# A change to a kernel

A Trainium2 kernel in Tile. Each change is traced through the code before it is run; then its result is given, and at the end why.

## The inputs

From the reference program:

~~~python
D_MODEL = 1024
BATCH = 1
SEQ = 256
DEPTH = 2
HEAD_DIM = 64
Q_BLOCK = 128
GLA_HEADS = 4
GLA_DK = 64
GLA_DV = 128
GLA_GATE_RANK = 16
GLA_GATE_TAU = 16.0
GLA_CHUNK = 64
DSA_HEADS = 8
IDX_HEADS = 8
IDX_DIM = 64
DSA_TOPK_MAX = 256
FOX_HEADS = 8
FORGET_BIAS_MEAN = 2.0
DIL_HEADS = 8
DIL_PATTERNS = ((128, 1), (512, 4), (2048, 16))
REL_BUCKETS = 32
REL_MAX_DIST = 2048
REL_HEADS = 8
D_FF = 2816
N_EXPERTS = 8
TOP_K = 2
D_FF_EXPERT = 3584
ALPHA = (2 * DEPTH) ** 0.25
BETA = (8 * DEPTH) ** -0.25
LN_EPS = 1e-5
AB_SPLITS = (GLA_HEADS * GLA_DK, GLA_HEADS * GLA_DK, GLA_HEADS * GLA_DV, GLA_HEADS * GLA_DV, GLA_GATE_RANK,
             DSA_HEADS * HEAD_DIM, DSA_HEADS * HEAD_DIM, DSA_HEADS * HEAD_DIM,
             IDX_HEADS * IDX_DIM, IDX_DIM, IDX_HEADS)
CD_SPLITS = (FOX_HEADS * HEAD_DIM, FOX_HEADS * HEAD_DIM, FOX_HEADS * HEAD_DIM, FOX_HEADS,
             DIL_HEADS * HEAD_DIM, DIL_HEADS * HEAD_DIM, DIL_HEADS * HEAD_DIM)
W_AB = sum(AB_SPLITS)
def setup_inputs(seed=0):
    out = dict(first_inputs(seed))
    for name, value in second_inputs(seed + 1).items():
        if name != "x":
            out[name + "_2"] = value
    return out
def setup_inputs(seed=0):
    import zlib
    import numpy as np
    out = dict(_drawn_inputs(seed))
    spreads = {}
    factors = {'b_gate_a': 4.054,
     'g_norm_a': 8.0,
     'b_forget': 33.664,
     'mix_norm_g_2': 5.167,
     'conv_b_2': 9.813,
     'conv_ln_g_2': 18.81,
     'conv_ln_b_2': 19.562,
     'ffn_norm_g_2': 3.972,
     'final_norm_g_2': 7.738}
    for name, (base, spread) in spreads.items():
        noise = np.random.default_rng([zlib.crc32(name.encode()), seed]).standard_normal(out[name].shape)
        drawn = base * np.exp(spread * noise) if base else spread * noise
        out[name] = jnp.asarray(drawn.astype(out[name].dtype))
    for name, factor in factors.items():
        out[name] = (out[name] * factor).astype(out[name].dtype)
    return out
~~~

## The kernel

This version passes the check below. Parts that the changes do not touch are left out, as marked.

~~~python
import math
from contextlib import ExitStack
import numpy as np
import concourse.bass as bass
import concourse.tile as tile
from concourse import mybir
from concourse._compat import with_exitstack
F32 = mybir.dt.float32
F32R = mybir.dt.float32r
BF16 = mybir.dt.bfloat16
I32 = mybir.dt.int32
U32 = mybir.dt.uint32
AF = mybir.ActivationFunctionType
ALU = mybir.AluOpType
AX = mybir.AxisListType
P = 128
D = 1024
T = 256
NEG = -1e30
ALPHA = 4.0 ** 0.25
FF = 2816
FFE = 3584
NE = 8
R_RAW = 3
N_SPLIT = 3
NATIVE2 = (0, 1, 4, 5, 6, 7)
class Buffers:
    def __init__(self):
        self.pools = []
    def add(self, pool, tag, n, until, since=0):
        self.pools.append((pool, tag, n, until, [(since, -1)] * n))
    def pick(self, i, done):
        free = [p for p in self.pools if i < p[3] and done(p[4][-p[2]][1])]
        if not free:
            return None
        pool, tag, _, _, used = min(free, key=lambda p: p[4][-p[2]][0])
        used.append((i, i))
        return pool, tag
class Stream:
    def __init__(self, tc, raw_pool, pool, blocks, n_raw=R_RAW, n_split=N_SPLIT, native=()):
# ... lines 41 to 46 left out
        self.n_raw = self.n_used = 0
        self.first = False
        self.limit = len(blocks)
        self.after = ()
        self.load_after = None
        self.before = {}
    def more(self, blocks, *pools, late=False):
        for pool, tag, n in pools:
            self.raw_bufs.add(pool, tag, n, self.n_used + blocks, self.n_raw if late else 0)
    def wider(self, blocks, pool, n, late=False):
        self.split_bufs.add(pool, None, n, self.n_used + blocks, self.n_used + len(self.ready) if late else 0)
    def _load(self, pool, tag):
        self.before.pop(self.n_raw, lambda: None)()
        raw = pool.tile([P, 2048], F32, tag=tag, name="wraw")
        with self.tc.issue_after(self.load_after.ins) if self.load_after else ExitStack():
            for c in self._parts(self.n_raw):
                self.nc.sync.dma_start(raw[:, c], self.blocks[self.n_raw][:, c])
        self.n_raw += 1
        self.raws.append(raw)
    def _parts(self, i):
        return [slice(0, 2048)] if i else [slice(0, 1024), slice(1024, 2048)]
    def _split(self, pool):
# ... lines 69 to 71 left out
        wh = pool.tile([P, 2048], F32R, tag="wh", name="wh")
        wl = pool.tile([P, 2048], F32R, tag="wl", name="wl")
# ... lines 74 to 80 left out
    def resume(self, after=(), n=None):
        self.after = after
        self.limit = len(self.blocks)
        if n is not None:
            self.limit = self.n_used + n
            self._fill()
    def take(self):
        if self.first:
            with self.tc.high_priority():
                self._fill()
        else:
            self._fill()
        self.n_used += 1
        return self.ready.pop(0)
# ... lines 95 to 112 left out
def tile_model(ctx, tc, io, out):
    nc = tc.nc
    cp = ctx.enter_context(tc.tile_pool(name="cp", bufs=1))
    xp = ctx.enter_context(tc.tile_pool(name="xp", bufs=6))
    rawp = ctx.enter_context(tc.tile_pool(name="rawp", bufs=R_RAW))
    wp = ctx.enter_context(tc.tile_pool(name="wp", bufs=N_SPLIT))
    sp = ctx.enter_context(tc.tile_pool(name="sp", bufs=4))
    ps = ctx.enter_context(tc.tile_pool(name="ps", bufs=1, space=bass.MemoryType.PSUM))
    def ffn_order(w1, w3, w2, n, lag=1):
        r = []
        for j in range(n):
            r += [w1[j], w3[j]]
            if j >= lag:
                r.append(w2[j - lag])
        return r + [w2[j] for j in range(n - lag, n)]
    NF, NM = FF // 256, FFE // 512
# ... lines 129 to 140 left out
    NW = len(moe_order)
# ... lines 142 to 149 left out
    def bank(group, name):
        i = groups[group][turns[group] % len(groups[group])]
        turns[group] += 1
        return ps.tile([P, 512], F32, tag="bank%d" % i, name=name)
    def mmt(name="mm"):
        return bank("mm", name)
    def mm(o, l, r, start, stop):
        nc.tensor.matmul(o, l, r, start=start, stop=stop, skip_group_check=True)
    def mm3(o, lh, ll, rh, rl, start, stop):
        mm(o, lh, rh, start, False)
        mm(o, lh, rl, False, False)
        mm(o, ll, rh, False, stop)
    def split_to(oh, ol, src):
        high = nc.scalar.activation(oh, src, AF.Copy)
        return high, nc.vector.tensor_tensor(ol, src, oh.bitcast(F32), op=ALU.subtract)
    def tok(tt):
        return slice(tt * P, (tt + 1) * P)
    def half(nh):
        return slice(nh * 512, (nh + 1) * 512)
    pows = []
    def load_small(t, ap):
        with tc.issue_after(pows[-1].ins) if pows else ExitStack():
            nc.gpsimd.dma_start(t, ap)
    def load_const(pool, name):
        ap = io[name]
        t = pool.tile(list(ap.shape), F32, tag=name, name=name, bufs=1)
        load_small(t, ap)
        return t
    def bcast(pool, ap, name):
        t = pool.tile([P, D], F32, tag=name, name=name, bufs=1)
        load_small(t, ap.partition_broadcast(P))
        return t
    def ln_params(pool, gi):
        return bcast(pool, io["ln_g"][gi], "lng"), bcast(pool, io["ln_b"][gi], "lnb")
    def transpose_tile(src, group, use):
        for kk in range(2):
            pt = bank(group, "ptr")
            for j in range(4):
                nc.tensor.transpose(pt[:, tok(j)], src[:, tok(kk * 4 + j)], ident)
            done = use(kk, pt.rearrange("p (j t) -> p j t", j=4))
        return done
    def parts_of(xT, tt, full=None):
        def split(kk, v):
            ks = slice(kk * 4, kk * 4 + 4)
            return split_to(xT[0][:, ks, tok(tt)], xT[1][:, ks, tok(tt)], v)
        vs = []
        def copy_first(kk, v):
            vs.append(v)
            nc.scalar.activation(full[:, kk * 4:kk * 4 + 4, tok(tt)], v, AF.Copy)
            if kk == 1:
                split(0, vs[0])
                return split(1, v)
        return split if full is None else copy_first
    def new_xT():
        h = xp.tile([P, 8, T], F32R, tag="b8", name="xTh")
        l = xp.tile([P, 8, T], F32R, tag="b8", name="xTl")
        return h, l
    def new_oT():
        h = xp.tile([P, 8, T], F32R, tag="b8", name="oTh")
        l = xp.tile([P, 8, T], F32R, tag="b8", name="oTl")
        return h, l
    def take8():
        return [w if w is None else w.rearrange("p (k n) -> p k n", k=8) for w in ws.take()]
    def take2():
        return [w.rearrange("p (k n) -> p k n", k=2) for w in ws.take()]
    def proj_cols(xT, full=None, group="mm"):
        wh, wl = take8()
        o = bank(group, "pc")
        for ct in range(2):
            for k in range(8):
                oc = o[:, ct * 256:(ct + 1) * 256]
                if wl is None:
                    mm(oc, wh[:, k, tok(ct)], full[:, k, :], k == 0, k == 7)
                else:
                    mm3(oc, wh[:, k, tok(ct)], wl[:, k, tok(ct)], xT[0][:, k, :], xT[1][:, k, :], k == 0, k == 7)
        return o.rearrange("p (c t) -> p c t", c=2)
    def proj_tok(xT, n=1, group="mm"):
        w_ = [take8() for _ in range(n)]
        o_ = [bank(group, "pt") for _ in range(n)]
        for tt in range(2):
            for (wh, wl), o in zip(w_, o_):
                for k in range(8):
                    mm3(o[:, tt * 256:(tt + 1) * 256], xT[0][:, k, tok(tt)], xT[1][:, k, tok(tt)],
                        wh[:, k, :], wl[:, k, :], k == 0, k == 7)
        o_ = [o.rearrange("p (c t) -> p c t", c=2) for o in o_]
        return o_ if n > 1 else o_[0]
    def proj_small(pool, xT, w, name):
# ... lines 237 to 240 left out
        s_ = pool.tile([8, T], F32, tag="psm", name="psm", bufs=1)
        nc.vector.tensor_copy(s_, o[:8, :T])
        def turn():
            r = mmt(name)[:, :16].rearrange("p (t h) -> p t h", t=2)
            for tt in range(2):
                nc.tensor.transpose(r[:, tt, :], s_[:, tok(tt)], ident[:8, :8])
            return r
        return turn
    def out_mms(acc, oT, w, k0, tt, first, last):
        for nh in range(2):
            for kk in range(2):
                mm3(acc[nh], oT[0][:, k0 + kk, tok(tt)], oT[1][:, k0 + kk, tok(tt)],
                    w[0][:, kk, half(nh)], w[1][:, kk, half(nh)], first and kk == 0, last and kk == 1)
    def new_acc(t):
        return [bank("acc%d" % t, "acc%d" % nh) for nh in range(2)]
    def rstd_of(var, eps, scale=1.0, n=1, parts=None):
        if parts is not None:
            var = sp.tile([P, 1], F32, tag="rs_v", name="rs_v")
            nc.gpsimd.tensor_tensor(var, parts[:, 0:1], parts[:, 1:2], op=ALU.add)
        v = sp.tile([P, n], F32, tag="rs_a%d" % n, name="rs_a")
        nc.gpsimd.tensor_scalar(v, var, scale, eps, op0=ALU.mult, op1=ALU.add)
        r = sp.tile([P, n], F32, tag="rs_b%d" % n, name="rs_b")
        pows.append(nc.gpsimd.tensor_tensor(r, v, mhalf[:, :n], op=ALU.pow))
        return r
    def residual_ln(pool, x, acc, params, xn, tt, use, n_r=2):
        with tc.high_priority():
            return _residual_ln(pool, x, acc, params, xn, tt, use, n_r)
    def _residual_ln(pool, x, acc, params, xn, tt, use, n_r):
        g, b = params
        r = pool.tile([P, D], F32, tag="r", name="r", bufs=n_r)
        s2 = sp.tile([P, 2], F32, tag="s2", name="s2")
        for nh in range(2):
            nc.vector.scalar_tensor_tensor(r[:, half(nh)], x[:, tt, half(nh)], ALPHA, acc[nh],
                                           op0=ALU.mult, op1=ALU.add, accum_out=s2[:, nh:nh + 1])
        nmu = sp.tile([P, 1], F32, tag="nmu", name="nmu")
        nc.vector.scalar_tensor_tensor(nmu, s2[:, 0:1], s2[:, 1:2], mrow, op0=ALU.add, op1=ALU.mult)
        ss = sp.tile([P, 1], F32, tag="ss", name="ss")
        squared = nc.scalar.activation(xn[:, tt], r, AF.Square, bias=nmu, scale=1.0, accum_out=ss)
        rs = rstd_of(ss, 1e-5, 1.0 / D)
        for nh in range(2):
# ... lines 281 to 286 left out
    def rms_tile(h, g, o):
        ss = sp.tile([P, 2], F32, tag="s2", name="ss")
        for nh in range(2):
            nc.scalar.activation(o[:, half(nh)], h[:, half(nh)], AF.Square, accum_out=ss[:, nh:nh + 1])
        rs = rstd_of(None, 1e-6, 1.0 / D, parts=ss)
        for nh in range(2):
            c = half(nh)
            nc.vector.scalar_tensor_tensor(o[:, c], h[:, c], rs, g[:, c], op0=ALU.mult, op1=ALU.mult)
    def ffn(fp, fr, fw, xT, n, finish):
        accs = [new_acc(0), new_acc(1)]
        ws.more(3 * n, (fr, "wraw", 4), late=True)
        ws.wider(3 * n, fw, 1, True)
        ws.first = False
        def gate(shape, h1, h3):
            s1 = fp.tile(shape, F32, tag="s1", name="s1")
            nc.scalar.activation(s1, h1, AF.Silu)
            a = fp.tile(shape, F32, tag="a", name="a")
            nc.vector.tensor_tensor(a, s1, h3, op=ALU.mult)
            return a
        def parts(a):
            ah = fp.tile([P, 2, T], F32R, tag="ah", name="ah")
            al = fp.tile([P, 2, T], F32R, tag="al", name="al")
            split_to(ah, al, a)
            return ah, al
        a = gate([P, 2, 256], *proj_tok(xT, 2))
        for j in range(1, n):
            h1 = proj_cols(xT)
            if j == 1:
                pt = mmt("pa")
                for ft in range(2):
                    for tt in range(2):
                        nc.tensor.transpose(pt[:, tok(ft * 2 + tt)], a[:, tt, tok(ft)], ident)
                aT = parts(pt.rearrange("p (f t) -> p f t", f=2))
            nxt = parts(gate([P, 2, T], h1, proj_cols(xT)))
            w = take2()
            if j < n - 1:
                for tt in range(2):
                    out_mms(accs[tt], aT, w, 0, tt, j == 1, False)
                aT = nxt
        w1 = take2()
        for tt in range(2):
            out_mms(accs[tt], aT, w, 0, tt, False, False)
            out_mms(accs[tt], nxt, w1, 0, tt, False, True)
            finish(tt, accs[tt])
    def make_rows(mk, oh, table, which):
        pb = mmt("pb")
        mm(pb[:8, :384], tabs[:, table, :], oh, True, True)
        sb = mk([8, 384], "sb")
        nc.vector.tensor_copy(sb, pb[:8, :384])
        scr = tc.dram_tile([8, 384], F32, name="scr%d" % which)
        load_small(scr, sb)
        rows = tc.dram_tile([P, 3072], F32, name="rows%d" % which)
        load_small(rows, scr.rearrange("h m -> (h m)").partition_broadcast(P))
        return rows
    def load_strip(pool, rows):
        st = pool.tile([P, 8, 256], F32, tag="strip", name="strip")
        src = bass.AP(tensor=rows.tensor, offset=rows.offset + 127, ap=[[3071, P], [384, 8], [1, 256]])
        load_small(st, src)
        return st
    def attention(mk, mkT, qT, kT, v, strip, extra, oT, k0, lg="lg", on_act=False):
        zs = {}
        def scores(tt, q):
            S = P * (tt + 1)
# ... lines 350 to 360 left out
            for j in range(2):
                z = mk([P, 2, 256], "z")
                mx = sp.tile([P, 2], F32, tag="mx", name="mx")
                nm = sp.tile([P, 2], F32, tag="nm", name="nm")
                sm = sp.tile([P, 2], F32, tag="sm", name="sm")
                rs = sp.tile([P, 2], F32, tag="rsm", name="rsm")
# ... lines 367 to 402 left out
    STEPS = ((0, 0), (0, 1), (1, 0), (1, 1))
    class Mix:
        def __init__(self, oT, finish):
            self.oT, self.finish = oT, finish
            self.w, self.acc = [], [None, None]
        def part(self, tt, i):
            if i == 0:
                self.acc[tt] = new_acc(tt)
            if i == len(self.w):
                self.w.append(take2())
            out_mms(self.acc[tt], self.oT, self.w[i], 2 * i, tt, i == 0, i == 3)
            if i == 3:
                self.finish(tt, self.acc[tt])
# ... lines 416 to 430 left out
    x = xp.tile([P, 2, D], F32, tag="b8", name="x0")
    ident = cp.tile([P, P], F32, tag="ident", name="ident")
    with tc.high_priority():
        nc.sync.dma_start(ident, io["c_ident"])
        for tt in range(2):
            ws.load_after = nc.sync.dma_start(x[:, tt], io["x"][tok(tt), :])
    mhalf = cp.tile([P, 4], F32, tag="mhalf", name="mhalf")
    nc.gpsimd.memset(mhalf, -0.5)
    mrow = cp.tile([P, 1], F32, tag="mrow", name="mrow")
    nc.gpsimd.memset(mrow, -1.0 / D)
    xT = new_xT()
    for tt in range(2):
        transpose_tile(x[:, tt], "mm", parts_of(xT, tt))
    tabs = load_const(cp, "tabs")
    cs = load_const(cp, "c_causal")
    nident = cp.tile([P, P], BF16, tag="nident", name="nident")
    nc.vector.tensor_scalar(nident, ident, NEG, None, op0=ALU.mult)
    with tc.tile_pool(name="l0", bufs=1) as lp:
        def t2(shape, name):
            return lp.tile(shape, F32, tag="t2", name=name, bufs=4)
        oT = new_oT()
        c01 = load_const(lp, "c_c01")
        sel = lp.tile([P, 2, 256], BF16, tag="sel", name="sel")
        qT = lp.tile([P, 4, T], F32, tag="qT", name="qT")
        kT = lp.tile([P, 4, T], F32, tag="kT", name="kT")
        vb = lp.tile([P, 2, 512], F32, tag="vb", name="vb")
        with tc.tile_pool(name="gla", bufs=1) as gp:
            def g2(shape, name):
                return gp.tile(shape, F32, tag="g2", name=name, bufs=4)
# ... lines 460 to 462 left out
            gnorm = gp.tile([P, P], F32, tag="gnorm", name="gnorm")
# ... lines 464 to 468 left out
            kiT = gp.tile([P, T], F32, tag="kiT", name="kiT")
            nc.scalar.activation(kiT, misc[:, 0, :], AF.Copy)
            gw = gp.tile([P, T], F32, tag="gw", name="gw")
# ... lines 472 to 474 left out
            qiT = gp.tile([P, 4, T], F32, tag="qiT", name="qiT")
# ... lines 476 to 478 left out
            wi = gp.tile([P, 2, 8], F32, tag="wi", name="wi")
# ... lines 480 to 485 left out
            for tt in range(2):
                S = P * (tt + 1)
                sc = gp.tile([P, 256], F32, tag="sc", name="sc", bufs=2)
# ... lines 489 to 504 left out
                for r in range(8):
                    m8 = sp.tile([P, 8], F32, tag="m8", name="m8")
# ... lines 507 to 519 left out
            va = gp.tile([P, 2, 512], F32, tag="va", name="va")
            for i in range(2):
                nc.scalar.activation(va[:, :, i * 256:(i + 1) * 256], proj_tok(xT), AF.Copy)
            sg = gp.tile([P, 2, 512], F32, tag="sg", name="sg")
# ... lines 524 to 528 left out
            for tt in range(2):
                QK = gp.tile([P, 2, 7, P], F32, tag="QK", name="QK")
                QX = gp.tile([P, 2, P], F32, tag="QX", name="QX", bufs=2)
                E2 = gp.tile([P, 2, 8, P], F32, tag="E2", name="E2")
# ... lines 533 to 579 left out
            for tt in range(2):
# ... lines 581 to 586 left out
                ss = sp.tile([P, 4], F32, tag="ssg", name="ssg")
# ... lines 588 to 602 left out
        with tc.tile_pool(name="t0", bufs=1) as tp, tc.tile_pool(name="t0w", bufs=2) as wo:
            lnp = ln_params(tp, 0)
            oh = tp.tile([33, 2, 384], F32, tag="oh", name="oh")
            nc.gpsimd.dma_start(oh, io["c_oh"][:, 1:3, :])
            ws.wider(6, wo, 2)
            xn = xp.tile([P, 2, D], F32, tag="b8", name="xn")
            xT2 = new_xT()
            scores, values = attention(t2, lambda sh, n: tp.tile(sh, F32, tag=n, name=n, bufs=2), qT, kT, vb,
                                       lambda h: strip[:, h, :], lambda h, tt: (nident, sel[:, tt, :P * (tt + 1)]), oT, 4)
            mix = Mix(oT, lambda tt, acc: residual_ln(tp, x, acc, lnp, xn, tt, parts_of(xT2, tt), 1))
            for i in range(2):
                scores(0, i)
                nc.scalar.activation(vb[:, :, i * 256:(i + 1) * 256], proj_tok(xT, group="pj"), AF.Copy)
            values(0, 0)
            mix.part(0, 0)
# ... lines 618 to 620 left out
            scores(1, 1)
            ws.first = False
            mix.part(0, 2)
            values(1, 0)
# ... lines 625 to 631 left out
    with tc.tile_pool(name="f0", bufs=2) as fp, tc.tile_pool(name="f0r", bufs=4) as fr, tc.tile_pool(name="f0w", bufs=1) as fw:
        lnp = ln_params(fp, 1)
        xn = xp.tile([P, 2, D], F32, tag="b8", name="xn")
        xT2 = new_xT()
        ffn(fp, fr, fw, xT, NF, lambda tt, acc: residual_ln(fp, x, acc, lnp, xn, tt, parts_of(xT2, tt)))
        x, xT = xn, xT2
    def choose(tt, pr):
        lgt, m8, t8, wk, ex, off = [sp.tile([P, 8], F32, tag="r8" + n, name=n)
                                    for n in ("lgt", "m8", "t8", "wk", "ex", "off")]
        nm, dn, rd = [sp.tile([P, 1], F32, tag="r1" + n, name=n) for n in ("nm", "dn", "rd")]
        nc.gpsimd.memset(t8, 3e38)
        nc.vector.tensor_copy(lgt, pr)
        nc.vector.max(m8, lgt)
        nc.vector.tensor_copy(t8[:, 0:2], m8[:, 0:2])
        nc.vector.match_replace(wk, t8, lgt, -3e38)
        nc.vector.tensor_scalar(sel[:, tt, :], wk, -3e38, None, op0=ALU.is_equal)
        pq = bank("pj", "pq")[:, :8]
        if tt == 1:
            mm(pq, tri[:, 1, :], sel[:, 0, :], True, False)
        mm(pq, tri[:, 0, :], sel[:, tt, :], tt == 0, True)
        nc.vector.tensor_scalar(off, sel[:, tt, :], -1e4, 1e4, op0=ALU.mult, op1=ALU.add)
        nc.vector.tensor_tensor(pos[:, tt, :], pq, off, op=ALU.add)
        nc.vector.tensor_scalar(nm, m8[:, 0:1], -1.0, None, op0=ALU.mult)
        nc.scalar.activation(ex, lgt, AF.Exp, bias=nm, scale=1.0)
        nc.vector.tensor_tensor(ex, ex, sel[:, tt, :], op=ALU.mult)
        nc.vector.tensor_reduce(dn, ex, axis=AX.X, op=ALU.add)
        nc.vector.reciprocal(rd, dn)
        nc.vector.tensor_scalar(comb[:, tt, :], ex, rd, None, op0=ALU.mult)
    spans = ctx.enter_context(ExitStack())
    mp = spans.enter_context(tc.tile_pool(name="moe", bufs=1))
    wrr = load_const(mp, "w_r")
    tri = mp.tile([P, 2, P], BF16, tag="tri", name="tri")
    iota = load_const(mp, "c_iota")
    sel = mp.tile([P, 2, 8], BF16, tag="msel", name="msel")
    comb = mp.tile([P, 2, 8], F32, tag="comb", name="comb")
    pos = mp.tile([P, 2, 8], F32, tag="pos", name="pos")
    mr0 = spans.enter_context(tc.tile_pool(name="mr0", bufs=2))
    ws.more(16 + NW, (mr0, "wraw", 2))
    with tc.tile_pool(name="l1", bufs=1) as lp:
        def t2(shape, name):
            return lp.tile(shape, F32, tag="t2", name=name, bufs=6)
# ... lines 673 to 675 left out
        with tc.tile_pool(name="fox", bufs=1) as gp:
            cF = load_const(gp, "c_F")
            bf = gp.tile([P, 8], F32, tag="bf", name="bf")
            load_small(bf, io["b_forget"].partition_broadcast(P))
            c16 = load_const(gp, "c_16")
            trif = load_const(gp, "c_tri")
            nc.vector.tensor_copy(tri, trif)
            wfr = load_const(gp, "w_f")
            wfh = gp.tile([P, 8, 8], F32R, tag="wfh", name="wfh")
            wfl = gp.tile([P, 8, 8], F32R, tag="wfl", name="wfl")
            split_to(wfh, wfl, wfr)
            R16 = gp.tile([16, 256], F32, tag="R16", name="R16")
            L16 = gp.tile([16, 8, 256], F32, tag="L16", name="L16")
            def forget():
# ... lines 690 to 692 left out
                fb = gp.tile([P, 2, 8], F32, tag="fb", name="fb")
                nc.vector.tensor_tensor(fb, pf, bf[:, None, :].to_broadcast([P, 2, 8]), op=ALU.add)
                L = gp.tile([P, 2, 2, 16], F32, tag="L", name="L")
                nc.gpsimd.memset(L, 0.0)
                neg_log_sigmoid(lambda sh, n: gp.tile(sh, F32, tag=n, name=n), L[:, :, 0, 0:8], fb, [P, 2, 8])
# ... lines 698 to 709 left out
            qT = gp.tile([P, 4, T], F32, tag="qT", name="qT")
            kT = gp.tile([P, 4, T], F32, tag="kT", name="kT")
            v = gp.tile([P, 2, 512], F32, tag="v", name="v")
            qT2 = lp.tile([P, 4, T], F32, tag="qT", name="qT2")
            kT2 = lp.tile([P, 4, T], F32, tag="kT", name="kT2")
            v2 = lp.tile([P, 2, 512], F32, tag="v", name="v2")
            def cols(t, i, scale, group="mm"):
                nc.scalar.activation(t[:, 2 * i:2 * i + 2, :], proj_cols(xT, group=group), AF.Copy, scale=scale)
# ... lines 718 to 739 left out
        with tc.tile_pool(name="t1", bufs=1) as tp, tc.tile_pool(name="t1w", bufs=1) as wo:
            lnp = ln_params(tp, 2)
            ws.wider(4, wo, 1)
            xn = xp.tile([P, 2, D], F32, tag="b8", name="xn")
            scores, values = attention(t2, t2, qT2, kT2, v2, lambda h: strip[:, h, :], None, oT, 4)
            copied, logits, xTf = [], [], []
            def router(tt):
                pr = bank("ppt", "pr")[:, :8]
                def use(kk, v):
                    if tt == 0:
                        t = t2([P, 4, P], "xTf")
                    else:
                        if kk == 0:
                            xTf.append(tp.tile([P, 8, P], F32, tag="r", name="xTf", bufs=1))
# ... lines 754 to 761 left out
                return use
            def finish(tt, acc):
                if tt == 1:
                    transpose_tile(xn[:, 0], "acc0", router(0))
                normed.extend(residual_ln(tp, x, acc, lnp, xn, tt, router(1) if tt else None, 1))
# ... lines 767 to 775 left out
            values(0, 1)
            ws.first = False
            mix.part(0, 2)
            scores(1, 1)
# ... lines 780 to 785 left out
    with tc.tile_pool(name="moer", bufs=4) as mr, tc.tile_pool(name="moe2", bufs=2) as m2:
        ws.first = False
        ws.more(NW, (mr, "wraw", 4))
        ws.more(NW, (xp, "b8", 1), late=True)
        xh = xp.tile([P, 2, D], F32R, tag="b8", name="xh")
        xl_ = xp.tile([P, 2, D], F32R, tag="b8", name="xl")
        y = xp.tile([P, 2, D], F32, tag="b8", name="y")
        for tt in range(2):
            with tc.issue_after((copied[-1] if tt else normed[-2]).ins):
                nc.scalar.activation(xh[:, tt], x[:, tt], AF.Copy)
                nc.scalar.activation(y[:, tt], x[:, tt], AF.Copy, scale=ALPHA)
            with tc.issue_after(normed[-1].ins):
                done = nc.vector.tensor_tensor(xl_[:, tt], x[:, tt], xh[:, tt].bitcast(F32), op=ALU.subtract)
        with tc.high_priority(), tc.issue_after(done.ins):
            choose(1, logits[0])
        def gather(e, base):
            Pm = m2.tile([P, 2, P], F32R, tag="Pm", name="Pm", bufs=1)
            for tt in range(2):
                with tc.issue_after(done.ins) if e + base == 0 else ExitStack():
                    nc.vector.tensor_scalar(Pm[:, tt, :], iota, float(base), pos[:, tt, e:e + 1],
                                            op0=ALU.add, op1=ALU.is_equal)
            eT = (m2.tile([P, 8, P], F32R, tag="eTh", name="eTh"), m2.tile([P, 8, P], F32R, tag="eTl", name="eTl"))
            xg = []
            for nh in range(2):
                pgx = mmt("pgx")
                for tt in range(2):
                    mm(pgx, Pm[:, tt, :], xh[:, tt, half(nh)], tt == 0, False)
                    mm(pgx, Pm[:, tt, :], xl_[:, tt, half(nh)], False, tt == 1)
                xg.append(m2.tile([P, 512], F32, tag=("oeh", "oel")[nh], name="xg", bufs=1))
                nc.scalar.activation(xg[nh], pgx, AF.Copy)
            for nh in range(2):
                pgt = mmt("pgt")
                for j in range(4):
                    nc.tensor.transpose(pgt[:, tok(j)], xg[nh][:, tok(j)], ident)
                ks = slice(nh * 4, nh * 4 + 4)
                split_to(eT[0][:, ks, :], eT[1][:, ks, :], pgt.rearrange("p (j t) -> p j t", j=4))
            ppt = mmt("ppm")
            for tt in range(2):
                nc.tensor.transpose(ppt[:, tok(tt)], Pm.bitcast(F32)[:, tt, :], ident)
            PT = m2.tile([P, 2, P], F32R, tag="PT", name="PT")
            nc.vector.tensor_copy(PT, ppt[:, :T].rearrange("p (t s) -> p t s", t=2))
            return eT, PT
        def scatter(e, PT, acc):
            oh_ = m2.tile([P, 2, 512], F32R, tag="oeh", name="oeh", bufs=1)
            ol_ = m2.tile([P, 2, 512], F32R, tag="oel", name="oel", bufs=1)
            for nh in range(2):
                split_to(oh_[:, nh], ol_[:, nh], acc[nh])
            def add():
                for tt in range(2):
                    for nh in range(2):
                        py = mmt("py")
                        mm(py, PT[:, tt, :], oh_[:, nh], True, False)
                        mm(py, PT[:, tt, :], ol_[:, nh], False, True)
                        nc.vector.scalar_tensor_tensor(y[:, tt, half(nh)], py, comb[:, tt, e:e + 1],
                                                       y[:, tt, half(nh)], op0=ALU.mult, op1=ALU.add,
                                                       accum_out=ysum[:, tt, nh:nh + 1])
            return add
        ysum = mp.tile([P, 2, 2], F32, tag="ysum", name="ysum")
        cnti = mp.tile([P, 1], I32, tag="cnti", name="cnti")
        def count():
            pc = mmt("pcnt")[:, :8]
            mm(pc, tri[:, 1, :], sel[:, 0, :], True, False)
            mm(pc, tri[:, 1, :], sel[:, 1, :], False, True)
            cnt = mp.tile([P, 1], F32, tag="cnt", name="cnt")
            nc.vector.tensor_reduce(cnt, pc, axis=AX.X, op=ALU.max)
            nc.vector.tensor_copy(cnti, cnt)
        def experts(st, base):
            eTs, accs_, adds = {0: gather(0, base)}, {}, []
            def down(e, j, aT):
                if j == 0:
                    accs_[e] = new_acc(e % 2)
                for b in range(2):
                    wh, wl = [w.rearrange("p (k n) -> p k n", k=2) for w in st.take()]
                    for nh in range(2):
                        for kk in range(2):
                            mm3(accs_[e][nh], aT[0][:, 2 * b + kk, :], aT[1][:, 2 * b + kk, :],
                                wh[:, kk, half(nh)], wl[:, kk, half(nh)],
                                j == 0 and b == 0 and kk == 0, j == NM - 1 and b == 1 and kk == 1)
                if j == NM - 1:
                    with tc.high_priority():
                        adds.append(scatter(e, eTs.pop(e)[1], accs_.pop(e)))
            def up(eT, name):
                h = mmt(name)
                for kh in range(2):
                    wh, wl = [w.rearrange("p (k n) -> p k n", k=4) for w in st.take()]
                    for kk in range(4):
                        k = kh * 4 + kk
                        mm3(h, eT[0][:, k, :], eT[1][:, k, :], wh[:, kk, :], wl[:, kk, :], k == 0, k == 7)
                return h
            def turn(a):
                pt = mmt("mpt")
                for ft in range(4):
                    nc.tensor.transpose(pt[:, tok(ft)], a[:, tok(ft)], ident)
                ah = m2.tile([P, 4, P], F32R, tag="mah", name="mah", bufs=1)
                al = m2.tile([P, 4, P], F32R, tag="mal", name="mal", bufs=1)
                split_to(ah, al, pt.rearrange("p (f t) -> p f t", f=4))
                return ah, al
            gated = None
            for e in range(NE):
                for j in range(NM):
                    eT, _ = eTs[e]
                    h1 = up(eT, "hh")
                    if gated is not None:
                        aT = turn(gated[2])
                    s1 = m2.tile([P, 512], F32, tag="ms1", name="ms1", bufs=1)
                    nc.scalar.activation(s1, h1, AF.Silu)
                    h3 = up(eT, "hh")
                    nc.vector.tensor_tensor(s1, s1, h3, op=ALU.mult)
                    if adds:
                        adds.pop()()
                    if gated is not None:
                        down(gated[0], gated[1], aT)
                    if j == NM - 2 and e + 1 < NE:
                        eTs[e + 1] = gather(e + 1, base)
                    gated = (e, j, s1)
                    if base == 0 and e == 0 and j == 1:
                        count()
            down(gated[0], gated[1], turn(gated[2]))
            with tc.high_priority():
                adds.pop()()
        ws.after, ws.limit = normed[-2:], second
        lnp = []
        def load_lnp():
            lnp.append(xp.tile([P, 2, D], F32, tag="b8", name="lnp"))
            for i, n in enumerate(("ln_g", "ln_b")):
                nc.sync.dma_start(lnp[0][:, i], io[n][3].partition_broadcast(P))
        ws.before[second] = load_lnp
        experts(ws, 0)
        rv = nc.values_load(cnti[0:1, 0:1], min_val=0, max_val=256)
        with tc.If(rv > P):
            experts(Stream(tc, mr, wp, moe_order, 1, 1), P)
        mixg = m2.tile([P, D], F32, tag="eTh", name="mixg")
        nc.gpsimd.dma_start(mixg, io["mix_g"].partition_broadcast(P))
        x = xp.tile([P, 2, D], F32, tag="b8", name="x4")
        xT = new_xT()
        xTf = xp.tile([P, 8, T], F32, tag="b8", name="xTf")
        g, b = lnp[0][:, 0], lnp[0][:, 1]
        us = []
        with tc.high_priority():
            for tt in range(2):
                nmu = sp.tile([P, 1], F32, tag="nmu", name="nmu")
                nc.vector.scalar_tensor_tensor(nmu, ysum[:, tt, 0:1], ysum[:, tt, 1:2], mrow, op0=ALU.add, op1=ALU.mult)
                u = m2.tile([P, D], F32, tag=("oeh", "oel")[tt], name="u", bufs=1)
                ss = sp.tile([P, 2], F32, tag="ss2", name="ss")
                for nh in range(2):
                    c = half(nh)
                    nc.scalar.activation(u[:, c], y[:, tt, c], AF.Square, bias=nmu, accum_out=ss[:, nh:nh + 1])
                    nc.vector.scalar_tensor_tensor(x[:, tt, c], y[:, tt, c], nmu, g[:, c], op0=ALU.add, op1=ALU.mult)
                rs = rstd_of(None, 1e-5, 1.0 / D, parts=ss)
                for nh in range(2):
                    c = half(nh)
                    nc.vector.scalar_tensor_tensor(x[:, tt, c], x[:, tt, c], rs, b[:, c], op0=ALU.mult, op1=ALU.add)
                us.append(u)
            for tt, u in enumerate(us):
                rms_tile(x[:, tt], mixg, u)
                done = transpose_tile(u, "acc%d" % tt, parts_of(xT, tt, xTf))
        ws.resume(done)
    spans.close()
    with tc.tile_pool(name="s1", bufs=1) as lp:
        def t2(shape, name):
            return lp.tile(shape, F32, tag="t2", name=name, bufs=6)
# ... lines 947 to 949 left out
        c512 = lp.tile([P, P], F32, tag="c512", name="c512")
        nc.gpsimd.memset(c512, 1.0 / 512.0)
        ones = lp.tile([P, P], F32, tag="ones", name="ones")
        nc.gpsimd.memset(ones, 1.0)
        oT = new_oT()
        ug = lp.tile([P, 4, T], F32, tag="ug", name="ug")
        ga = lp.tile([P, 4, T], F32, tag="ga", name="ga")
        cv = lp.tile([P, 4, T], F32, tag="cv", name="cv")
# ... lines 958 to 962 left out
        qT = lp.tile([P, 4, T], F32, tag="qT", name="qT")
        kT = lp.tile([P, 4, T], F32, tag="kT", name="kT")
# ... lines 965 to 968 left out
        v = lp.tile([P, 2, 512], F32, tag="v", name="v")
        scores, values = attention(t2, t2, qT, kT, v, lambda h: strip[:, h, :], None, oT, 0, on_act=True)
        def conv(ct):
            nc.scalar.activation(cv[:, ct, :], ug[:, ct, :], AF.Identity, bias=cpar[:, 0, ct:ct + 1],
                                 scale=cw[:, ct, 30:31])
            for j in range(30):
                back = 30 - j
                nc.vector.scalar_tensor_tensor(cv[:, ct, back:], ug[:, ct, :T - back], cw[:, ct, j:j + 1],
                                               cv[:, ct, back:], op0=ALU.mult, op1=ALU.add)
# ... lines 978 to 984 left out
        with tc.tile_pool(name="t2", bufs=1) as tp, tc.tile_pool(name="t2w", bufs=1) as wo:
            ffng = bcast(tp, io["ffn_g"], "ffng")
            ws.wider(4, wo, 1)
            xn = xp.tile([P, 2, D], F32, tag="b8", name="h1")
            xT = new_xT()
            def finish(tt, acc):
                for nh in range(2):
                    nc.vector.tensor_tensor(xn[:, tt, half(nh)], x[:, tt, half(nh)], acc[nh], op=ALU.add)
                u = tp.tile([P, D], F32, tag="u", name="u", bufs=2)
                rms_tile(xn[:, tt], ffng, u)
                transpose_tile(u, "acc%d" % tt, parts_of(xT, tt))
# ... lines 996 to 1007 left out
            vr = sp.tile([P, 2], F32, tag="vr", name="vr")
# ... lines 1009 to 1011 left out
            dg = lp.tile([P, 2, P], F32, tag="dg", name="dg")
# ... lines 1013 to 1025 left out
    with tc.tile_pool(name="f2", bufs=2) as fp, tc.tile_pool(name="f2r", bufs=4) as fr, tc.tile_pool(name="f2w", bufs=1) as fw:
        fing = bcast(fp, io["fin_g"], "fing")
        o = xp.tile([P, 2, D], F32, tag="b8", name="o")
        def last(tt, acc):
            r = fp.tile([P, D], F32, tag="r", name="r")
            for nh in range(2):
                nc.vector.tensor_tensor(r[:, half(nh)], x[:, tt, half(nh)], acc[nh], op=ALU.add)
            rms_tile(r, fing, o[:, tt])
            for nh in range(2):
                (nc.sync, nc.scalar)[nh].dma_start(out[tok(tt), half(nh)], o[:, tt, half(nh)])
        ffn(fp, fr, fw, xT, NF, last)
def _buckets(max_dist, dist):
    f = np.float32
    d = np.maximum(dist, 1).astype(f)
    large = 16 + (np.log(d / f(16)) / f(math.log(max_dist / 16)) * f(16)).astype(np.int32)
    large = np.minimum(large, 31)
    return np.where(dist < 16, np.maximum(dist, 0), large)
def _constants():
# ... lines 1044 to 1050 left out
    E = np.zeros((P, 9, P), f)
    M = np.zeros((P, 8, P), f)
# ... lines 1053 to 1074 left out
    F = np.zeros((P, 384), f)
# ... lines 1076 to 1091 left out
def _kn(w):
    n = w.shape[1] // 256
    return np.ascontiguousarray(w.reshape(8, P, n, 256).transpose(2, 1, 0, 3)).reshape(n, P, 2048)
def _k2(w):
    n = w.shape[0] // 256
    return np.ascontiguousarray(w.reshape(n, 2, P, 1024).transpose(0, 2, 1, 3)).reshape(n, P, 2048)
# ... lines 1098 to 1140 left out
def build(arrays):
    import concourse.bacc as _bacc
    nc = _bacc.Bacc("TRN2", target_bir_lowering=False, num_devices=1)
    io = {n: nc.dram_tensor("in_" + n + "_dram", a.shape, mybir.dt.from_np(a.dtype), kind="ExternalInput").ap()
          for n, a in arrays.items()}
    out = nc.dram_tensor("out_0_dram", (T, D), F32, kind="ExternalOutput").ap()
    with tile.TileContext(nc) as tc:
        tile_model(tc, io, out)
    return nc
def kernel(**inputs):
    from concourse.bass_utils import run_bass_kernel_spmd as _run
    arrays = _layout(inputs)
    nc = build(arrays)
    r = _run(nc, [{"in_" + n + "_dram": a for n, a in arrays.items()}], core_ids=[0])
    return r.results[0]["out_0_dram"].reshape(1, T, D)
~~~

## The check

Each version is built for the chip and then run in the instruction-level simulator with its race detector on. The run must end, and the outputs must be finite and agree with the reference within bounds. A version can fail by a data race, a semaphore race, a deadlock, NaN or inf, wrong values, a read of memory that it has not written, or a refusal by the build. The simulator fills memory that was never written with NaN and refuses most reads of bytes that still belong to an earlier tile. Tile gives a tile its slot at its first write; tiles of one tag take their slots in the order in which the code first writes them, while other ready work may be reordered; a deadlock over slots is found when the kernel is built.

## Change 1, to the kernel above

~~~diff
--- before.py
+++ after.py
@@ -17,6 +17,7 @@
 D = 1024
 T = 256
 NEG = -1e30
+ZROW = 8 * 256
 ALPHA = 4.0 ** 0.25
 FF = 2816
 FFE = 3584
@@ -657,6 +658,20 @@
         nc.vector.tensor_reduce(dn, ex, axis=AX.X, op=ALU.add)
         nc.vector.reciprocal(rd, dn)
         nc.vector.tensor_scalar(comb[:, tt, :], ex, rd, None, op0=ALU.mult)
+    def rows_of(tt):
+        wk, bad = [sp.tile([P, 8], F32, tag="r8" + n, name=n) for n in ("rwk", "bad")]
+        m8 = sp.tile([P, 8], F32, tag="r8rm", name="rm8")
+        nc.vector.tensor_tensor(wk, eoff, pos[:, tt, :], op=ALU.subtract)
+        nc.vector.max(m8, wk)
+        nc.vector.tensor_scalar(ri[:, tt, :], m8[:, 0:2], -1.0, None, op0=ALU.mult)
+        nc.vector.tensor_scalar(bad, pos[:, tt, :], float(P), -2e4, op0=ALU.is_ge, op1=ALU.mult)
+        nc.vector.tensor_tensor(wk, wk, bad, op=ALU.add)
+        nc.vector.tensor_scalar(wk[:, NE - 1:NE], wk[:, NE - 1:NE], -2e4, None, op0=ALU.add)
+        nc.vector.max(m8, wk)
+        nc.vector.tensor_scalar(rg[:, tt, :], m8[:, 0:2], -1.0, float(ZROW), op0=ALU.mult, op1=ALU.min)
+        for k in range(2):
+            nc.vector.scalar_tensor_tensor(bad, wk, m8[:, k:k + 1], comb[:, tt, :], op0=ALU.is_equal, op1=ALU.mult,
+                                           accum_out=gk[:, tt, k:k + 1])
     spans = ctx.enter_context(ExitStack())
     mp = spans.enter_context(tc.tile_pool(name="moe", bufs=1))
     wrr = load_const(mp, "w_r")
@@ -665,6 +680,20 @@
     sel = mp.tile([P, 2, 8], BF16, tag="msel", name="msel")
     comb = mp.tile([P, 2, 8], F32, tag="comb", name="comb")
     pos = mp.tile([P, 2, 8], F32, tag="pos", name="pos")
+    ri = mp.tile([P, 2, 2], I32, tag="ri", name="ri")
+    rg = mp.tile([P, 2, 2], I32, tag="rg", name="rg")
+    gk = mp.tile([P, 2, 2], F32, tag="gk", name="gk")
+    eoff = mp.tile([P, 8], F32, tag="eoff", name="eoff")
+    for e in range(NE):
+        nc.gpsimd.memset(eoff[:, e:e + 1], -256.0 * e)
+    zero = mp.tile([P, 512], F32, tag="zero", name="zero")
+    nc.gpsimd.memset(zero, 0.0)
+    xg_d = tc.dram_tile([NE * 256, D], F32, name="xg_d")
+    yg_d = tc.dram_tile([ZROW + 1, D], F32, name="yg_d")
+    for e in range(NE):
+        nc.gpsimd.dma_start(xg_d[e * 256:(e + 1) * 256].rearrange("(p t) (h c) -> p (t h) c", p=P, h=2),
+                            zero[:, None, :].to_broadcast([P, 4, 512]))
+    nc.gpsimd.dma_start(yg_d[ZROW:ZROW + 1].rearrange("o (h c) -> o h c", h=2), zero[0:1, None, :].to_broadcast([1, 2, 512]))
     mr0 = spans.enter_context(tc.tile_pool(name="mr0", bufs=2))
     ws.more(16 + NW, (mr0, "wraw", 2))
     with tc.tile_pool(name="l1", bufs=1) as lp:
@@ -798,33 +827,54 @@
                 done = nc.vector.tensor_tensor(xl_[:, tt], x[:, tt], xh[:, tt].bitcast(F32), op=ALU.subtract)
         with tc.high_priority(), tc.issue_after(done.ins):
             choose(1, logits[0])
-        def gather(e, base):
+        def sent(e, base):
             Pm = m2.tile([P, 2, P], F32R, tag="Pm", name="Pm", bufs=1)
             for tt in range(2):
                 with tc.issue_after(done.ins) if e + base == 0 else ExitStack():
                     nc.vector.tensor_scalar(Pm[:, tt, :], iota, float(base), pos[:, tt, e:e + 1],
                                             op0=ALU.add, op1=ALU.is_equal)
+            return Pm
+        def fetch(e, base):
+            xg = m2.tile([P, 2, 512], F32, tag="xg", name="xg", bufs=1)
+            nc.gpsimd.dma_start(xg.rearrange("p h c -> p (h c)"), xg_d[e * 256 + base:e * 256 + base + P])
+            return xg
+        def gather(e, base, xg=None):
+            if xg is None:
+                Pm = sent(e, base)
+                xg = m2.tile([P, 2, 512], F32, tag="xg", name="xg", bufs=1)
+                for nh in range(2):
+                    pgx = mmt("pgx")
+                    for tt in range(2):
+                        mm(pgx, Pm[:, tt, :], xh[:, tt, half(nh)], tt == 0, False)
+                        mm(pgx, Pm[:, tt, :], xl_[:, tt, half(nh)], False, tt == 1)
+                    nc.scalar.activation(xg[:, nh], pgx, AF.Copy)
             eT = (m2.tile([P, 8, P], F32R, tag="eTh", name="eTh"), m2.tile([P, 8, P], F32R, tag="eTl", name="eTl"))
-            xg = []
-            for nh in range(2):
-                pgx = mmt("pgx")
-                for tt in range(2):
-                    mm(pgx, Pm[:, tt, :], xh[:, tt, half(nh)], tt == 0, False)
-                    mm(pgx, Pm[:, tt, :], xl_[:, tt, half(nh)], False, tt == 1)
-                xg.append(m2.tile([P, 512], F32, tag=("oeh", "oel")[nh], name="xg", bufs=1))
-                nc.scalar.activation(xg[nh], pgx, AF.Copy)
             for nh in range(2):
                 pgt = mmt("pgt")
                 for j in range(4):
-                    nc.tensor.transpose(pgt[:, tok(j)], xg[nh][:, tok(j)], ident)
+                    nc.tensor.transpose(pgt[:, tok(j)], xg[:, nh, tok(j)], ident)
                 ks = slice(nh * 4, nh * 4 + 4)
                 split_to(eT[0][:, ks, :], eT[1][:, ks, :], pgt.rearrange("p (j t) -> p j t", j=4))
+            return eT
+        def back(e, base):
+            Pm = sent(e, base)
             ppt = mmt("ppm")
             for tt in range(2):
                 nc.tensor.transpose(ppt[:, tok(tt)], Pm.bitcast(F32)[:, tt, :], ident)
-            PT = m2.tile([P, 2, P], F32R, tag="PT", name="PT")
+            PT = m2.tile([P, 2, P], F32R, tag="PT", name="PT", bufs=1)
             nc.vector.tensor_copy(PT, ppt[:, :T].rearrange("p (t s) -> p t s", t=2))
-            return eT, PT
+            return PT
+        def store(e, acc):
+            oe = m2.tile([P, 2, 512], F32, tag="xo", name="oe", bufs=1)
+            for nh in range(2):
+                nc.scalar.activation(oe[:, nh], acc[nh], AF.Copy)
+            nc.gpsimd.dma_start(yg_d[e * 256:e * 256 + P], oe.rearrange("p h c -> p (h c)"))
+        def collect():
+            for tt in range(2):
+                for k in range(2):
+                    gy = m2.tile([P, D], F32, tag="gy", name="gy")
+                    nc.gpsimd.indirect_dma_start(gy, None, yg_d, bass.IndirectOffsetOnAxis(ap=rg[:, tt, k:k + 1], axis=0))
+                    nc.vector.scalar_tensor_tensor(y[:, tt], gy, gk[:, tt, k:k + 1], y[:, tt], op0=ALU.mult, op1=ALU.add)
         def scatter(e, PT, acc):
             oh_ = m2.tile([P, 2, 512], F32R, tag="oeh", name="oeh", bufs=1)
             ol_ = m2.tile([P, 2, 512], F32R, tag="oel", name="oel", bufs=1)
@@ -840,6 +890,11 @@
                                                        y[:, tt, half(nh)], op0=ALU.mult, op1=ALU.add,
                                                        accum_out=ysum[:, tt, nh:nh + 1])
             return add
+        for tt in range(2):
+            rows_of(tt)
+            for k in range(2):
+                nc.gpsimd.indirect_dma_start(xg_d, bass.IndirectOffsetOnAxis(ap=ri[:, tt, k:k + 1], axis=0), x[:, tt], None)
+        largest = []
         ysum = mp.tile([P, 2, 2], F32, tag="ysum", name="ysum")
         cnti = mp.tile([P, 1], I32, tag="cnti", name="cnti")
         def count():
@@ -850,7 +905,7 @@
             nc.vector.tensor_reduce(cnt, pc, axis=AX.X, op=ALU.max)
             nc.vector.tensor_copy(cnti, cnt)
         def experts(st, base):
-            eTs, accs_, adds = {0: gather(0, base)}, {}, []
+            eTs, accs_, adds, PTs = {0: gather(0, base, fetch(0, base) if base else None)}, {}, [], {}
             def down(e, j, aT):
                 if j == 0:
                     accs_[e] = new_acc(e % 2)
@@ -863,7 +918,12 @@
                                 j == 0 and b == 0 and kk == 0, j == NM - 1 and b == 1 and kk == 1)
                 if j == NM - 1:
                     with tc.high_priority():
-                        adds.append(scatter(e, eTs.pop(e)[1], accs_.pop(e)))
+                        if e in PTs:
+                            adds.append(scatter(e, PTs.pop(e), accs_.pop(e)))
+                        else:
+                            store(e, accs_.pop(e))
+                    if e == NE - 2 and base == 0:
+                        collect()
             def up(eT, name):
                 h = mmt(name)
                 for kh in range(2):
@@ -883,7 +943,7 @@
             gated = None
             for e in range(NE):
                 for j in range(NM):
-                    eT, _ = eTs[e]
+                    eT = eTs[e]
                     h1 = up(eT, "hh")
                     if gated is not None:
                         aT = turn(gated[2])
@@ -895,11 +955,17 @@
                         adds.pop()()
                     if gated is not None:
                         down(gated[0], gated[1], aT)
+                    if j == 1 and e + 1 < NE:
+                        xg = fetch(e + 1, base)
+                    if j == 2 and (base or e == NE - 1):
+                        PTs[e] = back(e, base)
                     if j == NM - 2 and e + 1 < NE:
-                        eTs[e + 1] = gather(e + 1, base)
+                        eTs[e + 1] = gather(e + 1, base, xg)
                     gated = (e, j, s1)
                     if base == 0 and e == 0 and j == 1:
                         count()
+                    if base == 0 and e == 1 and j == 1:
+                        largest.append(nc.values_load(cnti[0:1, 0:1], min_val=0, max_val=256))
             down(gated[0], gated[1], turn(gated[2]))
             with tc.high_priority():
                 adds.pop()()
@@ -911,8 +977,7 @@
                 nc.sync.dma_start(lnp[0][:, i], io[n][3].partition_broadcast(P))
         ws.before[second] = load_lnp
         experts(ws, 0)
-        rv = nc.values_load(cnti[0:1, 0:1], min_val=0, max_val=256)
-        with tc.If(rv > P):
+        with tc.If(largest[0] > P):
             experts(Stream(tc, mr, wp, moe_order, 1, 1), P)
         mixg = m2.tile([P, D], F32, tag="eTh", name="mixg")
         nc.gpsimd.dma_start(mixg, io["mix_g"].partition_broadcast(P))
~~~

### Trace

1. The diff, hunk by hunk.
 - `ZROW = 2048`: the index of a spare row.
 - `rows_of(tt)`: three `sp` tags of [P,8]; writes `ri`, `rg`, `gk`.
 - `mp` tiles: `ri`, `rg`, `gk`, `eoff`, `zero` [P,512]; DRAM tiles `xg_d` [2048,1024] and `yg_d` [2049,1024]; nine zeroing DMAs.
 - `gather` is split into `sent`, `fetch`, `gather`, `back`; new `m2` tag `xg`; `PT` goes to one slot.
 - `store`, `collect`: new `m2` tags `xo` (bufs 1) and `gy` (pool default, 2).
 - Four indirect scatters of `x[:, tt]` into `xg_d`; list `largest`.
 - `experts`: `PTs`; `store` or `scatter`; `collect` at e = 6; `values_load` moved to e = 1, j = 1.

2. Arithmetic of `rows_of`. `pos` is the rank for a chosen expert and 1e4 + rank otherwise. `wk = eoff - pos` is -(256e + rank) for the chosen, at least -2047, and at most -1e4 for the rest. The two largest are therefore the two chosen rows, and `ri` is in 0..2047. A rank of 128 or more, or expert 7, pushes `wk` below -2e4, where `ALU.min` with 2048 selects the zero row. If such an entry still ranks second, its `comb` multiplies zeros. All integers stay far below 2^24, so fp32 is exact. Whether `accum_out` sums when `op1` is `mult` is not printed; the other `scalar_tensor_tensor` uses with `accum_out` have `op1=ALU.add`. That point stays open.

3. Who writes what the indirect DMAs read? `xg_d` is zeroed whole: "(p t) (h c) -> p (t h) c" gives p = 128, t = 2, h = 2, so four runs of 512, matching `[P, 4, 512]`. The scatters then write unique rows, since the rank is unique in each expert. `fetch(e, base)` reads 128 rows inside that. In `yg_d`, rows 256e..256e+127 for e = 0..6 are written by `store`, and row 2048 by the zero DMA. `collect` gathers only those, because rank 128 and above and e = 7 go to row 2048. The unwritten upper halves are not addressed.

4. Order of `y` and `ysum`. `down(6, 6)` runs at e = 7, j = 0 and calls `store(6, ...)`, then `collect()`. `PTs[7]` is built at e = 7, j = 2, and the final `down(7, 6)` calls `scatter`, so `adds.pop()()` has an entry and writes `ysum` from the final `y`. With `base` = 128 every expert has a `PT` from `back` at j = 2. For e = 0..6 at base 0 `adds` stays empty, and `if adds` guards it. `largest` is appended at e = 1, after `count()` at e = 0, so it has a value before the `If`.

5. Slots of single-buffered tags. `xg` for e + 1 is first written by `fetch` at j = 1, and its last reader is `gather` at j = 5; the previous `xg` was last read at j = 5 of the expert before. `xo` is read only by its own store DMA. No cycle shows here.

6. Space is the remaining question: `m2` gains `xg`, `xo` and `gy` while the big pools are all open. While `m2` is open, so are `cp`, `xp`, `rawp`, `wp`, `sp`, `mp`, `mr0` and `mr`: `spans.close()` comes after the block, and `mr`/`m2` are in one `with`. Per-partition bytes:
 - `xp`: 6 × 8192 = 49152 (tag `b8`, [P,8,256] of 4 bytes).
 - `rawp`: 3 × 8192 = 24576 (`bufs=R_RAW`, [P,2048]).
 - `wp`: 3 × (8192 + 8192) = 49152 (`wh` and `wl`).
 - `mr`: 4 × 8192 = 32768.
 - `mr0`: 2 × 8192 = 16384.
 These sum to 172032.

7. Old `m2`: `Pm` 1024; `eTh` and `eTl` 2 × 4096 each, 16384; `oeh` and `oel` 4096 each (the larger of the [P,512] and [P,2,512] tiles), 8192; `PT` 2 × 1024 = 2048; `ms1` 2048; `mah` and `mal` 4096 together. Total 33792. With step 6 this gives 205824.

8. The limit: the Trainium skill, "SBUF — State Buffer", gives 224 KiB active per partition and about 208 KiB usable after 16 KiB for DMA descriptors, which is about 212,800 bytes. The old kernel therefore leaves about 7,000 bytes for `cp`, `sp` and `mp`. Printed parts of these are `ident` 512, `nident` 256, `tri` 512 and many small `sp` tags of four 32-byte slots. That is consistent with a kernel that passes with little to spare.

9. Test of that limit in the other heavy phase, `f0`: 122880 for `xp`, `rawp`, `wp`; `fr` 32768; `fw` 16384; `fp` with `lng` and `lnb` 8192, `r` 8192, `s1` 4096, `a` 4096, `ah` and `al` 8192, together 32768. The sum is 204800, below about 208 KiB again, with room for `cp` and `sp`. The count agrees with the passing code.

10. New `m2`: `Pm` 1024, `eTh`/`eTl` 16384, `oeh`/`oel` 8192 (still used by `scatter` and `u`), `PT` 1024, `ms1` 2048, `mah`/`mal` 4096, `xg` 4096, `xo` 4096, `gy` 2 × 4096 = 8192. Total 49152, a growth of 15360. Then 172032 + 49152 = 221184, which is at least 8192 above the about 208 KiB before any byte of `cp`, `sp` and `mp`. `mp` also gains `zero`, 2048, plus four small tiles of 32 each, 2176 in all; `sp` gains three tags × 4 × 32 = 384.

11. Could a slot be shared or unneeded? `gy` names its own tag and inherits `bufs=2`; `xg` and `xo` have distinct tags; a tag shares slots only with itself. The only reduction is `PT`, counted. `rawp` and `wp` belong to `ctx` and stay open to the end, whatever `Buffers.pick` chooses. How `Stream.__init__` registers its pools is left out, but the printed `bufs` and the tiles in `_load` and `_split` fix their sizes.

12. Even against the full 224 KiB, 229376, the printed total is 221184 + 2176 + 384 = 223744, leaving 5632 for the old `cp`, `sp` and `mp`, with no descriptor scratch although the kernel issues many DMAs from GpSimd. So the conclusion does not hinge on a few bytes at the 208 KiB line: the overrun there is at least 10752 bytes.

13. Weighing. Routing rows, zero row, gather order, `ysum` and the counter load all close on printed lines; the sum by `accum_out` is open but would only matter at run time. The space overrun is certain on every schedule and is met while the kernel is built, before any instruction runs. The forecast is a refusal by the build for lack of SBUF in the MoE block, when `m2` with `xg`, `xo` and `gy` is placed.

Verdict before the run: the build refuses it (chance of passing: 6 in 100).

### Result

The version was refused by the build.

~~~text
ValueError: Not enough space for pool "moe2" with 48 kb per partition, max_allocated=0 in MemoryType.SB. There was 30.59375 kb per partition left
  Pool allocated at kernel.py:815
  line 1218, in kernel: nc = build(arrays)
  line 1213, in build: tile_model(tc, io, out)
~~~

## Trying a fix

Step 10 found it: `moe2` asks 48 kb where 30.59375 is left, so 17824 bytes must go. `xg`, `xo` and `gy` add 16384, though their lives never overlap those of `oeh`/`oel`; sharing leaves 1440. `zero` holds 2048 in `mp` after its last use.

~~~diff
--- before.py
+++ after.py
@@ -687,15 +687,15 @@
     for e in range(NE):
         nc.gpsimd.memset(eoff[:, e:e + 1], -256.0 * e)
-    zero = mp.tile([P, 512], F32, tag="zero", name="zero")
-    nc.gpsimd.memset(zero, 0.0)
     xg_d = tc.dram_tile([NE * 256, D], F32, name="xg_d")
     yg_d = tc.dram_tile([ZROW + 1, D], F32, name="yg_d")
-    for e in range(NE):
-        nc.gpsimd.dma_start(xg_d[e * 256:(e + 1) * 256].rearrange("(p t) (h c) -> p (t h) c", p=P, h=2),
-                            zero[:, None, :].to_broadcast([P, 4, 512]))
-    nc.gpsimd.dma_start(yg_d[ZROW:ZROW + 1].rearrange("o (h c) -> o h c", h=2), zero[0:1, None, :].to_broadcast([1, 2, 512]))
     mr0 = spans.enter_context(tc.tile_pool(name="mr0", bufs=2))
     ws.more(16 + NW, (mr0, "wraw", 2))
     with tc.tile_pool(name="l1", bufs=1) as lp:
+        zero = lp.tile([P, 512], F32, tag="zero", name="zero")
+        nc.gpsimd.memset(zero, 0.0)
+        for e in range(NE):
+            nc.gpsimd.dma_start(xg_d[e * 256:(e + 1) * 256].rearrange("(p t) (h c) -> p (t h) c", p=P, h=2),
+                                zero[:, None, :].to_broadcast([P, 4, 512]))
+        nc.gpsimd.dma_start(yg_d[ZROW:ZROW + 1].rearrange("o (h c) -> o h c", h=2), zero[0:1, None, :].to_broadcast([1, 2, 512]))
         def t2(shape, name):
             return lp.tile(shape, F32, tag="t2", name=name, bufs=6)
@@ -836,5 +836,5 @@
             return Pm
         def fetch(e, base):
-            xg = m2.tile([P, 2, 512], F32, tag="xg", name="xg", bufs=1)
+            xg = m2.tile([P, 2, 512], F32, tag="oeh", name="xg", bufs=1)
             nc.gpsimd.dma_start(xg.rearrange("p h c -> p (h c)"), xg_d[e * 256 + base:e * 256 + base + P])
             return xg
@@ -842,5 +842,5 @@
             if xg is None:
                 Pm = sent(e, base)
-                xg = m2.tile([P, 2, 512], F32, tag="xg", name="xg", bufs=1)
+                xg = m2.tile([P, 2, 512], F32, tag="oeh", name="xg", bufs=1)
                 for nh in range(2):
                     pgx = mmt("pgx")
@@ -866,5 +866,5 @@
             return PT
         def store(e, acc):
-            oe = m2.tile([P, 2, 512], F32, tag="xo", name="oe", bufs=1)
+            oe = m2.tile([P, 2, 512], F32, tag="oel", name="oe", bufs=1)
             for nh in range(2):
                 nc.scalar.activation(oe[:, nh], acc[nh], AF.Copy)
@@ -873,5 +873,5 @@
             for tt in range(2):
                 for k in range(2):
-                    gy = m2.tile([P, D], F32, tag="gy", name="gy")
+                    gy = m2.tile([P, D], F32, tag=("oeh", "oel")[k], name="gy", bufs=1)
                     nc.gpsimd.indirect_dma_start(gy, None, yg_d, bass.IndirectOffsetOnAxis(ap=rg[:, tt, k:k + 1], axis=0))
                     nc.vector.scalar_tensor_tensor(y[:, tt], gy, gk[:, tt, k:k + 1], y[:, tt], op0=ALU.mult, op1=ALU.add)
~~~

`moe2` falls to 32768 bytes and 31328 + 2048 = 33376 are left; `l1` takes over what `mp` gives up, so that phase is unchanged. `scatter` and its add end before `fetch` at j = 1, and `gather` ends at j = 5 before `store`, so one slot each forms no cycle. Still open: the sum by `accum_out` with `mult`, and how the check treats the unwritten rows of `yg_d`. Chance of passing: 77 in 100.

The patched version passed the check.

The run confirms that the patched pools fit and the outputs agree with the reference; it was not run on a chip. The patch cures the fault for the check and keeps the change's routing. It gives up the separate slots: `xg` now shares a slot with a `gy`, and `oe` with the other, so the two `gy` tiles no longer have two slots of their own. Neither the sharing nor the move of `zero` was tested alone.

## Why change 1 failed

The rule is the message's: a pool must fit in what the pools still open around it leave. Before the change these lines were protected by a narrow margin. Taking back the change's 2560 bytes in `mp` and `sp` gives 33888 bytes of room for the old pool of 33792, so 96 were spare.

On a chip. The build refuses this version, so no program exists and nothing reaches a chip.

The trace in hindsight. Steps 6, 7 and 10 decided it, and they hold; the growth that step 10 counts in `mp` and `sp` has to be added to that of `m2`. Step 12's lower bound of 10752 holds: with the old `cp`, `sp` and `mp` included, the message gives 17824. Step 11 names the left-out `Stream.__init__`, but its count uses only the printed `bufs` and tile shapes. The failing result cannot settle step 2's doubt about `accum_out` with `op1=ALU.mult`; the patched version keeps that line and agrees with the reference in the simulator, which bears out the sum. The run showed no second fault.

To carry over. When a change adds tags to a pool, multiply each new tag by its own `bufs` or the pool's default, and add the pools still open around it, including tiles that the same change puts in outer pools.
